# A change to a kernel

A Trainium2 kernel in raw Bass for eight cores. Each change is traced through the code before it is run; then its result is given, and at the end why.

## The inputs

From the reference program:

~~~python
D_MODEL = 1024
BATCH = 16
SEQ = 4096
DEPTH = 2
DEC_BATCH = 8
DEC_SEQ = 64
PAST_LEN = 4096
D_MIX = D_MODEL
POOL_WIDTH = D_MIX // 2
POOL_GROUPS = 4
POOL_GROUP_DIM = POOL_WIDTH // POOL_GROUPS
POOL_WINDOWS = (2, 4, 8, 16)
POOL_KEEP = max(POOL_WINDOWS) - 1
SGU_WIDTH = D_MIX - POOL_WIDTH
SGU_HEADS = 4
SGU_HEAD_DIM = SGU_WIDTH // SGU_HEADS
SGU_CHUNK = 128
D_IN = POOL_WIDTH + 2 * SGU_WIDTH
D_FF = 4 * D_MODEL
N_MOD = 6
EPS = 1e-6
def setup_inputs(seed: int = 0) -> dict:
    key = jax.random.key(seed)
    ks = jax.random.split(key, 20)
    f32 = jnp.float32
    nrm = lambda k, shape: jax.random.normal(k, shape, f32)
    return {
        "x_prompt": nrm(ks[0], (BATCH, SEQ, D_MODEL)),
        "x_sample": nrm(ks[1], (DEC_BATCH, DEC_SEQ, D_MODEL)),
        "state_pool": nrm(ks[2], (DEPTH, DEC_BATCH, POOL_KEEP, POOL_WIDTH)),
        "c_prompt": nrm(ks[3], (BATCH, D_MODEL)),
        "c_sample": nrm(ks[4], (DEC_BATCH, D_MODEL)),
        "w_ada": nrm(ks[5], (DEPTH, D_MODEL, N_MOD * D_MODEL)) * (0.5 * D_MODEL ** -0.5),
        "b_ada": nrm(ks[6], (DEPTH, N_MOD * D_MODEL)) * 0.02,
        "norm_mix_g": 1.0 + 0.05 * nrm(ks[7], (DEPTH, D_MODEL)),
        "w_in": nrm(ks[8], (DEPTH, D_MODEL, D_IN)) * D_MODEL ** -0.5,
        "w_pool": nrm(ks[9], (DEPTH, POOL_GROUPS, POOL_GROUP_DIM, POOL_GROUP_DIM)) * POOL_GROUP_DIM ** -0.5,
        "pool_scale": 1.0 + 0.1 * nrm(ks[10], (DEPTH, POOL_WIDTH)),
        "v_norm_g": 1.0 + 0.05 * nrm(ks[11], (DEPTH, SGU_WIDTH)),
        "v_norm_b": 0.02 * nrm(ks[12], (DEPTH, SGU_WIDTH)),
        "w_spatial": nrm(ks[13], (DEPTH, SGU_HEADS, SGU_CHUNK, SGU_CHUNK)) * SGU_CHUNK ** -0.5,
        "b_spatial": 1.0 + 0.1 * nrm(ks[14], (DEPTH, SGU_HEADS, SGU_CHUNK)),
        "w_out": nrm(ks[15], (DEPTH, D_MIX, D_MODEL)) * D_MIX ** -0.5,
        "norm_ffn_g": 1.0 + 0.05 * nrm(ks[16], (DEPTH, D_MODEL)),
        "w_ff1": nrm(ks[17], (DEPTH, D_MODEL, D_FF)) * D_MODEL ** -0.5,
        "w_ff2": nrm(ks[18], (DEPTH, D_FF, D_MODEL)) * D_FF ** -0.5,
        "final_norm_g": 1.0 + 0.05 * nrm(ks[19], (D_MODEL,)),
    }
~~~

## The kernel

This version passes the check below. Parts that the changes do not touch are left out, as marked.

~~~python
import numpy as np
from contextlib import ExitStack
import concourse.bass as bass
import concourse.mybir as mybir
from concourse.bass_utils import run_bass_kernel_spmd
F32 = mybir.dt.float32
BF16 = mybir.dt.bfloat16
AF = mybir.ActivationFunctionType
ALU = mybir.AluOpType
NCORES = 8
D = 1024
KD = 8
DEPTH = 2
SEQ = 4096
DEC = 64
NTOK = 2 * SEQ + DEC
TILE = 1024
TILEW = TILE + 64
SUB = 512
EPS = 1e-6
RING = 5
NTI = 8
NTL = NTI * DEPTH
NBANK = 8
NNF = 3
NRF = 2
POOL_W = (2, 4, 8, 16)
C_C = 0
C_BADA = 24
C_GMIX = 120
C_GFFN = 136
C_GFIN = 152
C_PSC = 160
C_GV = 168
C_BV = 176
C_INV = 184
NSMALL = 248
class Sub:
    def __init__(self, ti, s):
# ... lines 40 to 43 left out
        else:
# ... lines 45 to 48 left out
            self.g0 = self.b * SEQ + t0
        self.cn = min(128, self.n)
        self.nch = self.n // self.cn
def subs_of(ti):
    return [Sub(ti, s) for s in range(3 if ti == NTI - 1 else 2)]
# ... lines 54 to 71 left out
NORM_NO = {key: n for n, key in enumerate(norm_order())}
NORM_AT = list(norm_order())
H_NO = {key: n for n, key in enumerate(k for k in NORM_AT if k[2])}
def fin_no(i, s):
    if i // DEPTH == NTI - 1 and s:
        return 2 * (i // DEPTH) + 3 - s
    return 2 * (i // DEPTH) + s
def build_nc():
    nc = bass.Bass("TRN2", target_bir_lowering=False)
    dt_in = lambda n, s: nc.dram_tensor(n, s, F32, kind="ExternalInput").ap()
    dt_out = lambda n, s: nc.dram_tensor(n, s, F32, kind="ExternalOutput").ap()
    x_fm = dt_in("x_fm", [128, KD, NTOK])
    smallp_d = dt_in("smallp", [128, NSMALL])
    bsrow_d = dt_in("bsrow", [DEPTH, 512])
    gbrow_d = dt_in("gbrow", [DEPTH, 1024])
    maskt_d = dt_in("maskt", [128, 128])
    wspT_d = dt_in("wspT", [128, DEPTH * 4 * 128])
    wpool_d = dt_in("wpool_l", [128, DEPTH * 4 * 128])
    statein_d = dt_in("statein", [128, DEPTH * 4 * 16])
    w_ada = dt_in("w_ada", [DEPTH, D, 6 * D])
    w_in = dt_in("w_in", [DEPTH, D, 1536])
    w_out = dt_in("w_out", [DEPTH, D, D])
    w_ff1 = dt_in("w_ff1", [DEPTH, D, 4 * D])
    w_ff2 = dt_in("w_ff2", [DEPTH, 4 * D, D])
    y_fm = dt_out("y_fm", [128, KD, NTOK])
    pool_out = dt_out("pool_out", [128, 3 * DEPTH * 4 * 16])
    vout = dt_out("vout", [DEPTH, DEC, 512])
    wo_fold = nc.dram_tensor("wo_fold", [DEPTH, 2, 128, 4096], BF16).ap()
    with ExitStack() as es:
        sb = lambda n, s, d: es.enter_context(nc.sbuf_tensor(n, s, d))
        sem = lambda n: es.enter_context(nc.semaphore(n))
        xs = [sb("xs%d" % j, [128, KD, SUB], F32) for j in range(3)] + [sb("xs3", [128, KD, DEC], F32)]
        h = sb("h", [128, KD, TILEW], BF16)
        Z = sb("Z", [128, 16 * TILEW], BF16)
        hid = Z[:, :].rearrange("p (f t) -> p f t", f=16)
        yab = Z[:, 0:8 * TILEW].rearrange("p (k t) -> p k t", k=8)
        u_t = Z[:, 8 * TILEW:12 * TILEW].rearrange("p (k t) -> p k t", k=4)
        n_t = Z[:, 12 * TILEW:12 * TILEW + 2048].rearrange("p (c n) -> p c n", c=4)
        sf = [sb("sf%d" % j, [128, SUB], F32) for j in range(4)]
        sums = [[sb("sums%d%d" % (j, q), [128, SUB], BF16) for q in range(2)] for j in range(2)]
        rs = [sb("rs%d" % j, [128, SUB], F32) for j in range(2)]
        nf = [sb("nf%d" % j, [128, SUB], F32) for j in range(NNF)]
        rf = [sb("rf%d" % j, [128, SUB], F32) for j in range(NRF)]
        sgu = sb("sgu", [128, SUB], F32)
        vg = [sb("vg%d" % j, [128, 512], F32) for j in range(4)]
        a_sub = sb("a_sub", [128, 4, 32 + SUB], F32)
        pa = sb("pa", [128, 16 + SUB], F32)
        pb = sb("pb", [128, 16 + SUB], F32)
        fix16 = sb("fix16", [128, 16], F32)
        st6 = sb("st6", [128, 4, 6], F32)
        mv = sb("mv", [128, 4, 2], F32)
        sd = sb("sd", [128, 4], F32)
        ring = [sb("ring%d" % j, [128, 4096], BF16) for j in range(RING)]
        smallp = sb("smallp_sb", [128, NSMALL], F32)
        scb = sb("scb", [128, KD, 3], BF16)
        mod = sb("mod", [128, DEPTH, 48, 3], F32)
        gm1 = sb("gm1", [128, DEPTH, KD, 3], F32)
        gm2 = sb("gm2", [128, DEPTH, KD, 3], F32)
        WT = sb("WT", [128, DEPTH * 4, 128], BF16)
        maskb = sb("maskb", [128, 128], BF16)
        Bt = sb("Bt", [128, DEPTH * 4, 128], F32)
        wpool = sb("wpool", [128, DEPTH * 4, 128], BF16)
        wpraw = xs[2][:, 2:4, :]
        statein = sb("statein_sb", [128, DEPTH, 4, 16], F32)
        halo = sb("halo", [128, DEPTH, 4, 16], F32)
        halo_s = sb("halo_s", [128, DEPTH, 4, 16], F32)
        ones = sb("ones", [128, 128], BF16)
        ps = [es.enter_context(nc.psum_tensor("ps%d" % i, [128, 512], F32)) for i in range(8)]
        WTraw = Z[:, 0:1024].rearrange("p (a t) -> p a t", t=128)
        bsr = [xs[2][:, l, :] for l in range(DEPTH)]
        bank_full = [sem("bank_full%d" % b) for b in range(NBANK)]
        bank_free = [sem("bank_free%d" % b) for b in range(NBANK)]
        ring_full = [sem("ring_full%d" % j) for j in range(RING)]
        x_in = [[sem("x_in%d%d" % (j, k)) for k in range(KD)] for j in range(4)]
        y_out = [[sem("y_out%d%d" % (j, k)) for k in range(KD)] for j in range(4)]
        small_in, state_in, bs_in = sem("small_in"), sem("state_in"), sem("bs_in")
        wsp_in, wpool_in = sem("wsp_in"), sem("wpool_in")
        wpool_done, fold_stored = sem("wpool_done"), sem("fold_stored")
        ones_done, wt_done, bt_done, scb_done = sem("ones_done"), sem("wt_done"), sem("bt_done"), sem("scb_done")
        gm_done = sem("gm_done")
        sq_done, sum_step = sem("sq_done"), sem("sum_step")
        rs_inv, nf_done, h_done, fin_done = sem("rs_inv"), sem("nf_done"), sem("h_done"), sem("fin_done")
        halo_in, halo_out = sem("halo_in"), sem("halo_out")
        pad_done, pool_step, d_done, fix_step = sem("pad_done"), sem("pool_step"), sem("d_done"), sem("fix_step")
        st_done, mv_done = sem("st_done"), sem("mv_done")
        sd_ln, sd_inv = sem("sd_ln"), sem("sd_inv")
        n_done, yb_done, hid_done = sem("n_done"), sem("yb_done"), sem("hid_done")
        gb_loaded, gb_step, gb_done = sem("gb_loaded"), sem("gb_step"), sem("gb_done")
        pool_stored = [[sem("pool_stored%d%d" % (b, l)) for l in range(DEPTH)] for b in range(3)]
        v_stored = sem("v_stored")
        G = {}
        F1_NO = {}
        FREES = []
        FOLD_AT = {}
        def bank(key):
            G[key] = len(G)
            return G[key] % NBANK, G[key] // NBANK
        def full(key):
            return bank_full[G[key] % NBANK], G[key] // NBANK + 1
        def evicted(key):
            return bank_free[G[key] % NBANK], G[key] // NBANK + 1
        def col(c):
            return smallp[:, c:c + 1]
        def sub_no(i, s):
            return 2 * i + s + (1 if i == NTL - 1 else 0)
        def chunks_before(i, s):
            n = 4 * (2 * i + min(s, 2))
            return n + (1 if i == NTL - 1 else 0)
        def tensor_program(e):
            count = {"block": 0, "f1": 0}
            def block_ready(kk):
                i = count["block"]
                count["block"] += 1
                e.wait_ge(ring_full[i % RING], 16 * (i // RING + 1))
                return ring[i % RING][:, :].rearrange("p (k n) -> p k n", k=kk)
            def block_freed(key, at=None):
                if at is None:
                    FREES.append(key)
                else:
                    FREES.insert(at, key)
            def bank_ready(key):
                b, nb = bank(key)
                if nb:
                    e.wait_ge(bank_free[b], nb)
                return b
            def spatial_bias(l):
                b = bank_ready(("bt", l))
                for hh in range(4):
                    ins = e.matmul(ps[b][:, hh * 128:(hh + 1) * 128], ones[:, :], WT[:, l * 4 + hh, :], start=True, stop=True)
                ins.then_inc(bank_full[b], 1)
            def ada_block(l, j):
                blk = block_ready(8)
                b = bank_ready(("ada", l, j))
                for m in range(4):
                    for k in range(KD):
                        ins = e.matmul(ps[b][:, m * 3:m * 3 + 3], blk[:, k, m * 128:(m + 1) * 128], scb[:, k, :],
                                       start=k == 0, stop=k == KD - 1)
                ins.then_inc(bank_full[b], 1)
                block_freed(("ada", l, j))
            def stats(i, sub, which):
                n, no = sub.n, NORM_NO[(i, sub.s, which)]
                b = bank_ready(("st", i, sub.s, which))
                for q in range(2):
                    e.wait_ge(sum_step, 3 * (2 * no + q + 1))
                    ins = e.matmul(ps[b][:, :n], ones[:, :], sums[no % 2][q][:, :n], start=q == 0, stop=q == 1)
                ins.then_inc(bank_full[b], 1)
            def pool_in(i, sub, blk):
                for g in range(4):
                    b = bank_ready(("a", i, sub.s, g))
                    for k in range(KD):
                        ins = e.matmul(ps[b][:, :sub.n], blk[:, k, g * 128:(g + 1) * 128], h[:, k, sub.c0:sub.c0 + sub.n],
                                       start=k == 0, stop=k == KD - 1)
                    ins.then_inc(bank_full[b], 1)
            def gate_u(i, sub, blk):
                for m in range(4):
                    b = bank_ready(("u", i, sub.s, m))
                    for k in range(KD):
                        ins = e.matmul(ps[b][:, :sub.n], blk[:, k, m * 128:(m + 1) * 128], h[:, k, sub.c0:sub.c0 + sub.n],
                                       start=k == 0, stop=k == KD - 1)
                    ins.then_inc(bank_full[b], 1)
            def gate_v(i, sub, blk, c):
                t = sub.c0 + c * sub.cn
                b = bank_ready(("v", i, sub.s, c))
                for k in range(KD):
                    if c == 0:
                        e.wait_ge(h_done, 8 * H_NO[(i, sub.s, 1)] + k + 1)
                    ins = e.matmul(ps[b][0:sub.cn, :], h[:, k, t:t + sub.cn], blk[:, k, :], start=k == 0, stop=k == KD - 1)
                ins.then_inc(bank_full[b], 1)
            def spatial(i, sub):
                l, cn = i % DEPTH, sub.cn
                e.wait_ge(n_done, chunks_before(i, sub.s) + sub.nch)
                for hh in range(4):
                    b = bank_ready(("sp", i, sub.s, hh))
                    for c in range(sub.nch):
                        ins = e.matmul(ps[b][:, c * cn:(c + 1) * cn], n_t[0:cn, c, hh * 128:(hh + 1) * 128],
                                       WT[0:cn, l * 4 + hh, 0:cn], start=True, stop=True)
                    ins.then_inc(bank_full[b], 1)
            def fold(l, half, blk):
                for g in range(4):
                    b = bank_ready(("wo", l, half, g))
                    e.matmul(ps[b][:, :], wpool[:, l * 4 + g, :], blk[:, g, :], start=True, stop=True).then_inc(bank_full[b], 1)
            def out_proj(i, sub, m, blk):
                if m == 0:
                    e.wait_ge(d_done, 4 * (sub_no(i, sub.s) + 1))
                    e.wait_ge(yb_done, 4 * (sub_no(i, sub.s) + 1))
                if i < DEPTH and m % 4 == 0:
                    for g in range(4):
# ... lines 259 to 265 left out
            def ff_up(i, half, sub, fc, blk):
                b = bank_ready(("f1", i, half, sub.s, fc))
                F1_NO[(i, half, sub.s, fc)] = count["f1"]
                count["f1"] += 1
                c = fc % 4 * 128
                for k in range(KD):
                    if half == 0 and fc == 0:
                        e.wait_ge(h_done, 8 * H_NO[(i, sub.s, 2)] + k + 1)
                    ins = e.matmul(ps[b][:, :sub.n], blk[:, k, c:c + 128], h[:, k, sub.c0:sub.c0 + sub.n],
                                   start=k == 0, stop=k == KD - 1)
                ins.then_inc(bank_full[b], 1)
            def ff_down(i, half, sub, m, blk):
                if m == 0:
                    e.wait_ge(hid_done, F1_NO[(i, half, sub.s, 15)] + 1)
                b = bank_ready(("f2", i, half, sub.s, m))
                c = m % 2 * 128
                for fc in range(16):
                    ins = e.matmul(ps[b][:, :sub.n], blk[:, fc, c:c + 128], hid[:, fc, sub.c0:sub.c0 + sub.n],
                                   start=fc == 0, stop=fc == 15)
                ins.then_inc(bank_full[b], 1)
# ... lines 286 to 291 left out
            for i in range(NTL):
                ti, l = divmod(i, DEPTH)
                subs = subs_of(ti)
                A, B, C = subs[0], subs[1], (subs[2] if len(subs) > 2 else None)
# ... lines 296 to 320 left out
                if C:
                    gate_v(i, C, bV, 0)
                    pool_in(i, C, bA)
                    gate_u(i, C, bU)
                block_freed(("v", i, subs[-1].s, subs[-1].nch - 1), 4 if i == 0 else None)
                block_freed(("a", i, subs[-1].s, 3), 6 if i == 0 else None)
                block_freed(("u", i, subs[-1].s, 3))
# ... lines 328 to 424 left out
        def scalar_program(e):
            count = {"nf": 0, "rf": 0, "sq": 0}
            def table(name):
                e.preload_act_table_set(name)
            def square(i, sub, which, k):
                n, no = sub.n, count["sq"]
                count["sq"] += 1
                if k % 4 == 0 and no:
                    e.wait_ge(sum_step, 3 * (no // 4))
                if which == 2:
                    e.wait_ge(*evicted(("o", i, sub.s, k)))
                elif which == 1 and i % DEPTH == 0:
                    e.wait_ge(x_in[sub.xj][k], 16 if sub.sample else 16 * (sub.q // 3 + 1))
                else:
                    e.wait_ge(*evicted(("f2", i - which, 1, sub.s, k)))
                e.activation(out=sf[k % 4][:, :n], in_=xs[sub.xj][:, k, :n], func=AF.Square).then_inc(sq_done, 1)
            def root(i, sub, which):
                no, n = NORM_NO[(i, sub.s, which)], sub.n
                if no >= 2:
                    j, s, w = NORM_AT[no - 2]
                    if w:
                        e.wait_ge(nf_done, 8 * (H_NO[(j, s, w)] + 1))
                    else:
                        e.wait_ge(fin_done, 8 * (fin_no(j, s) + 1))
                key = ("st", i, sub.s, which)
                b, r = G[key] % NBANK, rs[no % 2]
                e.wait_ge(*full(key))
                e.activation(out=r[:, :n], in_=ps[b][:, :n], func=AF.Ln, bias=EPS, scale=1.0 / D).then_inc(bank_free[b], 1)
                e.wait_ge(*evicted(key))
                e.activation(out=r[:, :n], in_=r[:, :n], func=AF.Exp, scale=-0.5).then_inc(rs_inv, 1)
            def affine(i, sub, which, k):
                l, n, no = i % DEPTH, sub.n, count["nf"]
                gm, j0 = (gm1, 0) if which == 1 else (gm2, 24)
                count["nf"] += 1
                if k == 0:
                    if i < DEPTH:
                        e.wait_ge(gm_done, 2 * l + which)
                        e.wait_ge(*evicted(("ada", l, j0 // 4 + 1)))
                        e.wait_ge(*evicted(("ada", l, j0 // 4)))
                    if which == 2:
                        e.wait_ge(*full(("u", i, sub.s, 3)))
                    elif i > 0 and not (sub.sample and i == NTL - 2):
                        e.wait_ge(*full(("f1", i - 1, 1, sub.s, 15)))
                e.wait_ge(nf_done, no + 1)
                e.activation(out=h[:, k, sub.c0:sub.c0 + n], in_=nf[no % NNF][:, :n], func=AF.Identity,
                             bias=mod[:, l, j0 + k, sub.b:sub.b + 1], scale=gm[:, l, k, sub.b:sub.b + 1]).then_inc(h_done, 1)
            def pool_in(i, sub, g):
                b = G[("a", i, sub.s, g)] % NBANK
                if g == 0:
                    e.wait_ge(halo_in, sub_no(i, sub.s) + 1)
                e.wait_ge(*full(("a", i, sub.s, g)))
                e.activation(out=a_sub[:, g, 32:32 + sub.n], in_=ps[b][:, :sub.n], func=AF.Identity).then_inc(bank_free[b], 1)
            def gate_u(i, sub):
                for m in range(4):
                    b = G[("u", i, sub.s, m)] % NBANK
                    e.wait_ge(*full(("u", i, sub.s, m)))
                    e.activation(out=u_t[:, m, sub.c0:sub.c0 + sub.n], in_=ps[b][:, :sub.n], func=AF.Gelu).then_inc(bank_free[b], 1)
            def gate_v(i, sub, c):
                if c == 0:
                    if sub_no(i, sub.s):
                        e.wait_ge(n_done, chunks_before(i, sub.s))
                    if i == NTL - 1 and sub.s == 0:
                        e.wait_ge(v_stored, 16)
                b = G[("v", i, sub.s, c)] % NBANK
                e.wait_ge(*full(("v", i, sub.s, c)))
                e.activation(out=vg[c][0:sub.cn, :], in_=ps[b][0:sub.cn, :], func=AF.Gelu).then_inc(bank_free[b], 1)
            def gate_root(i, sub):
                no = sub_no(i, sub.s)
                e.wait_ge(mv_done, chunks_before(i, sub.s) + sub.nch)
                e.activation(out=sd[0:sub.cn, 0:sub.nch], in_=mv[0:sub.cn, 0:sub.nch, 1], func=AF.Ln, bias=EPS).then_inc(sd_ln, 1)
                e.wait_ge(sd_ln, no + 1)
                e.activation(out=sd[0:sub.cn, 0:sub.nch], in_=sd[0:sub.cn, 0:sub.nch], func=AF.Exp, scale=-0.5).then_inc(sd_inv, 1)
            def fold(l, half):
                j = FOLD_AT[(l, half)] % RING
                for g in range(4):
                    key = ("wo", l, half, g)
                    b = G[key] % NBANK
                    e.wait_ge(*full(key))
                    e.activation(out=ring[j][:, g * 512:(g + 1) * 512], in_=ps[b][:, :], func=AF.Identity).then_inc(bank_free[b], 1)
            def ff_relu(i, half, sub, fc):
                no = count["rf"]
                count["rf"] += 1
                b = G[("f1", i, half, sub.s, fc)] % NBANK
                if no >= NRF:
                    e.wait_ge(hid_done, no - NRF + 1)
                e.wait_ge(*full(("f1", i, half, sub.s, fc)))
                e.activation(out=rf[no % NRF][:, :sub.n], in_=ps[b][:, :sub.n], func=AF.Relu).then_inc(bank_free[b], 1)
            table("silu_and_others")
            e.wait_ge(small_in, 16)
            e.activation(out=scb[:, :, :], in_=smallp[:, C_C:C_C + 24].rearrange("p (k b) -> p k b", b=3),
                         func=AF.Silu).then_inc(scb_done, 1)
            table("natural_log_exp_and_others")
            first = Sub(0, 0)
            for k in range(KD):
                square(0, first, 1, k)
            root(0, first, 1)
            for k in range(KD):
                affine(0, first, 1, k)
            for k in range(KD):
                square(0, Sub(0, 1), 1, k)
            for i in range(NTL):
                ti, l = divmod(i, DEPTH)
                subs = subs_of(ti)
                A, B, C = subs[0], subs[1], (subs[2] if len(subs) > 2 else None)
                late = l == 0 and ti > 0
                if late:
                    table("gelu_and_others")
                    for k in range(4):
                        square(i, B, 1, k)
                    gate_v(i, A, 0)
                    gate_v(i, A, 1)
                    for k in range(4, 8):
                        square(i, B, 1, k)
                    gate_v(i, A, 2)
                    gate_v(i, A, 3)
                    table("natural_log_exp_and_others")
                    root(i, B, 1)
                    affine(i, B, 1, 0)
                    affine(i, B, 1, 1)
                    gate_root(i, A)
                    for g in range(4):
                        pool_in(i, A, g)
                        if g < 3:
                            affine(i, B, 1, 2 + 2 * g)
                            affine(i, B, 1, 3 + 2 * g)
                else:
                    root(i, B, 1)
                    table("gelu_and_others")
                    gate_v(i, A, 0)
                    gate_v(i, A, 1)
                    affine(i, B, 1, 0)
                    affine(i, B, 1, 1)
                    gate_v(i, A, 2)
                    affine(i, B, 1, 2)
                    affine(i, B, 1, 3)
                    gate_v(i, A, 3)
                    affine(i, B, 1, 4)
                    table("natural_log_exp_and_others")
                    affine(i, B, 1, 5)
                    pool_in(i, A, 0)
                    affine(i, B, 1, 6)
                    pool_in(i, A, 1)
                    affine(i, B, 1, 7)
                    gate_root(i, A)
                    pool_in(i, A, 2)
                    pool_in(i, A, 3)
                table("gelu_and_others")
                gate_u(i, A)
                if C:
                    for k in range(KD):
                        square(i, C, 1, k)
                for c in range(4):
                    gate_v(i, B, c)
                table("natural_log_exp_and_others")
                if C:
                    root(i, C, 1)
                pool_in(i, B, 0)
                pool_in(i, B, 1)
                gate_root(i, B)
                pool_in(i, B, 2)
                pool_in(i, B, 3)
                if C:
                    for k in range(KD):
                        affine(i, C, 1, k)
                table("gelu_and_others")
                gate_u(i, B)
                if C:
                    gate_v(i, C, 0)
                    for g in range(4):
                        pool_in(i, C, g)
                    gate_u(i, C)
                table("natural_log_exp_and_others")
                if C:
                    gate_root(i, C)
                if i < DEPTH:
                    fold(l, 0)
                    fold(l, 1)
                for k in range(KD):
                    square(i, A, 2, k)
                root(i, A, 2)
                for k in range(KD):
                    affine(i, A, 2, k)
                for k in range(KD):
                    square(i, B, 2, k)
                for fc in range(12):
                    ff_relu(i, 0, A, fc)
                    if fc == 3:
                        root(i, B, 2)
                    if fc == 4:
                        affine(i, B, 2, 0)
                    if 4 <= fc < 11:
                        affine(i, B, 2, fc - 3)
                if C:
                    for k in range(KD):
                        square(i, C, 2, k)
                for fc in range(12):
                    ff_relu(i, 0, B, fc)
                    if C and fc == 1:
                        root(i, C, 2)
                    if C and 2 <= fc < 10:
                        affine(i, C, 2, fc - 2)
                if C:
                    for fc in range(12):
                        ff_relu(i, 0, C, fc)
                for sub in subs:
                    for fc in range(12, 16):
                        ff_relu(i, 0, sub, fc)
                if late:
                    last = Sub(ti - 1, 1)
                    for k in range(KD):
                        square(i - 1, last, 0, k)
                    root(i - 1, last, 0)
                ahead = l == 1 and ti + 1 < NTI
                nxt = Sub(ti + 1, 0) if ahead else None
                for fb in range(4):
                    for sub in subs:
# ... lines 641 to 669 left out
        def vector_program(e):
            count = {"nf": 0, "fix": 0}
            def modulation(l, j):
                key = ("ada", l, j)
                b = G[key] % NBANK
                e.wait_ge(*full(key))
                c = C_BADA + l * 48 + j * 4
                e.tensor_tensor(out=mod[:, l, j * 4:j * 4 + 4, :], in0=ps[b][:, 0:12].rearrange("p (j b) -> p j b", b=3),
                                in1=smallp[:, c:c + 4].unsqueeze(2).to_broadcast([128, 4, 3]), op=ALU.add).then_inc(bank_free[b], 1)
            def norm_scale(l, which):
                gm, j0, c = (gm1, 8, C_GMIX + l * 8) if which == 1 else (gm2, 32, C_GFFN + l * 8)
                e.wait_ge(*evicted(("ada", l, j0 // 4)))
                e.wait_ge(*evicted(("ada", l, j0 // 4 + 1)))
                e.scalar_tensor_tensor(out=gm[:, l, :, :], in0=mod[:, l, j0:j0 + 8, :], scalar=1.0,
                                       in1=smallp[:, c:c + 8].unsqueeze(2).to_broadcast([128, 8, 3]), op0=ALU.add,
                                       op1=ALU.mult).then_inc(gm_done, 1)
            def sum_up(i, sub, which, k):
                if k % 4 == 0:
# ... lines 688 to 693 left out
                if k % 4 == 3:
                    if no >= 2:
                        j, s, w = NORM_AT[no - 2]
                        e.wait_ge(*full(("st", j, s, w)))
                    out = sums[no % 2][k // 4]
                else:
                    out = sf[0]
                e.tensor_tensor(out=out[:, :n], in0=sf[0][:, :n], in1=sf[k % 4][:, :n], op=ALU.add).then_inc(sum_step, 1)
            def norm_rows(i, sub, which, k):
                n, no, f = sub.n, NORM_NO[(i, sub.s, which)], count["nf"]
                count["nf"] += 1
                e.wait_ge(rs_inv, no + 1)
                if f >= NNF:
                    e.wait_ge(h_done, f - NNF + 1)
                e.tensor_tensor(out=nf[f % NNF][:, :n], in0=xs[sub.xj][:, k, :n], in1=rs[no % 2][:, :n],
                                op=ALU.mult).then_inc(nf_done, 1)
            def norm_final(i, sub, k):
                n, no, x = sub.n, NORM_NO[(i, sub.s, 0)], xs[sub.xj]
                e.wait_ge(rs_inv, no + 1)
                e.scalar_tensor_tensor(out=x[:, k, :n], in0=x[:, k, :n], scalar=col(C_GFIN + k), in1=rs[no % 2][:, :n],
                                       op0=ALU.mult, op1=ALU.mult).then_inc(fin_done, 1)
            def halo_before(i, sub):
                l, no = i % DEPTH, 4 * sub_no(i, sub.s)
                if no:
                    e.wait_ge(d_done, no)
                    e.wait_ge(halo_out, no // 4)
                if sub.sample:
                    e.wait_ge(state_in, 16)
                    e.tensor_copy(out=a_sub[:, :, 16:32], in_=statein[:, l, :, :]).then_inc(halo_in, 1)
                elif sub.start:
                    e.memset(a_sub[:, :, 16:32], 0.0).then_inc(halo_in, 1)
                else:
                    e.tensor_copy(out=a_sub[:, :, 16:32], in_=halo[:, l, :, :]).then_inc(halo_in, 1)
            def halo_after(i, sub):
                l = i % DEPTH
                if sub.s == 0 and i // DEPTH == 4:
                    e.wait_ge(pool_stored[0][l], 16)
                keep = halo_s if sub.sample else halo
                e.tensor_copy(out=keep[:, l, :, :], in_=a_sub[:, :, sub.n + 16:sub.n + 32]).then_inc(halo_out, 1)
            def pooling(i, sub, g):
                n, w = sub.n, 16 + sub.n
                dd = yab[:, g, sub.c0:sub.c0 + n]
                row, fin, size = a_sub[:, g, :], (pa, pb)[g % 2], POOL_W[g]
                done = 4 * sub_no(i, sub.s) + g
                e.wait_ge(*evicted(("a", i, sub.s, g)))
                if done:
                    e.wait_ge(d_done, done)
                else:
                    e.wait_ge(pad_done, 1)
                if g == 0:
                    e.tensor_tensor(out=fin[:, 1:w], in0=row[:, 17:16 + w], in1=row[:, 16:15 + w], op=ALU.add).then_inc(pool_step, 1)
                else:
                    e.tensor_tensor_scan(fin[:, 0:w], row[:, 16:16 + w], row[:, 16 - size:16 + w - size], 0.0, ALU.add,
                                         ALU.subtract).then_inc(pool_step, 1)
                e.wait_ge(pool_step, done + 1)
                a = row[:, 16:16 + w]
                diff = e.scalar_tensor_tensor(out=dd, in0=fin[:, 16:w], scalar=1.0 / POOL_W[g], in1=a[:, 16:w],
                                              op0=ALU.mult, op1=ALU.subtract)
                if sub.start:
                    diff.then_inc(fix_step, 1)
                    e.tensor_tensor(out=fix16[:, 0:15], in0=fin[:, 16:31],
                                    in1=smallp[:, C_INV + g * 16:C_INV + g * 16 + 15], op=ALU.mult).then_inc(fix_step, 1)
                    count["fix"] += 2
                    e.wait_ge(fix_step, count["fix"])
                    e.tensor_tensor(out=dd[:, 0:15], in0=fix16[:, 0:15], in1=a[:, 16:31], op=ALU.subtract).then_inc(d_done, 1)
                else:
                    diff.then_inc(d_done, 1)
            def gate_stats(i, sub, c):
                cn, no = sub.cn, chunks_before(i, sub.s)
                e.wait_ge(*evicted(("v", i, sub.s, c)))
                e.bn_stats(st6[0:cn, c, :], vg[c][0:cn, :]).then_inc(st_done, 1)
                e.wait_ge(st_done, no + c + 1)
                e.bn_aggr(mv[0:cn, c, :], st6[0:cn, c, :]).then_inc(mv_done, 1)
            def gate_norm(i, sub):
                l, cn, no = i % DEPTH, sub.cn, sub_no(i, sub.s)
                e.wait_ge(sd_inv, no + 1)
                if sub.s:
                    e.wait_ge(*full(("sp", i, sub.s - 1, 3)))
                for c in range(sub.nch):
                    e.tensor_scalar(n_t[0:cn, c, :], vg[c][0:cn, :], mv[0:cn, c, 0:1], sd[0:cn, c:c + 1], ALU.subtract,
                                    ALU.mult).then_inc(n_done, 1)
            def gate_result(i, sub):
                l, cn = i % DEPTH, sub.cn
                e.wait_ge(n_done, chunks_before(i, sub.s) + 1)
                e.tensor_scalar(vg[0][0:cn, :], vg[0][0:cn, :], mv[0:cn, 0, 0:1], sd[0:cn, 0:1], ALU.subtract,
                                ALU.mult).then_inc(gb_step, 1)
                e.wait_ge(gb_step, 2 * l + 1)
                e.wait_ge(gb_loaded, 32 * (l + 1))
                e.tensor_tensor(out=vg[0][0:cn, :], in0=vg[0][0:cn, :], in1=pa[0:cn, 0:512], op=ALU.mult).then_inc(gb_step, 1)
                e.wait_ge(gb_step, 2 * l + 2)
                e.tensor_tensor(out=vg[0][0:cn, :], in0=vg[0][0:cn, :], in1=pb[0:cn, 0:512], op=ALU.add).then_inc(gb_done, 1)
            def spatial(i, sub, hh):
                l, n, cn, nch = i % DEPTH, sub.n, sub.cn, sub.nch
                b = G[("sp", i, sub.s, hh)] % NBANK
                done = 4 * sub_no(i, sub.s) + hh
                if done:
                    e.wait_ge(yb_done, done)
                e.wait_ge(*full(("sp", i, sub.s, hh)))
                e.scalar_tensor_tensor(out=sgu[:, :n].rearrange("p (c t) -> p c t", c=nch),
                                       in0=ps[b][:, :n].rearrange("p (c t) -> p c t", c=nch), scalar=col(C_GV + l * 4 + hh),
                                       in1=Bt[:, l * 4 + hh, 0:cn].unsqueeze(1).to_broadcast([128, nch, cn]),
                                       op0=ALU.mult, op1=ALU.add).then_inc(bank_free[b], 1)
                e.wait_ge(*evicted(("sp", i, sub.s, hh)))
                e.wait_ge(*evicted(("u", i, sub.s, hh)))
                e.tensor_tensor(out=yab[:, 4 + hh, sub.c0:sub.c0 + n], in0=sgu[:, :n], in1=u_t[:, hh, sub.c0:sub.c0 + n],
                                op=ALU.mult).then_inc(yb_done, 1)
            def residual(key, sub, m, gate):
                n, x, l = sub.n, xs[sub.xj], key[1] % DEPTH
                b = G[key] % NBANK
                if key[1] < DEPTH:
                    e.wait_ge(*evicted(("ada", l, (gate + m) // 4)))
                e.wait_ge(*full(key))
                e.scalar_tensor_tensor(out=x[:, m, :n], in0=ps[b][:, :n], scalar=mod[:, l, gate + m, sub.b:sub.b + 1],
                                       in1=x[:, m, :n], op0=ALU.mult, op1=ALU.add).then_inc(bank_free[b], 1)
            def mixed(i, sub, m):
                residual(("o", i, sub.s, m), sub, m, 16)
            def channel(i, half, sub, m):
                residual(("f2", i, half, sub.s, m), sub, m, 40)
            def ff_square(i, half, sub, fc):
                no = F1_NO[(i, half, sub.s, fc)]
                e.wait_ge(*evicted(("f1", i, half, sub.s, fc)))
                e.tensor_tensor(out=hid[:, fc, sub.c0:sub.c0 + sub.n], in0=rf[no % NRF][:, :sub.n], in1=rf[no % NRF][:, :sub.n],
                                op=ALU.mult).then_inc(hid_done, 1)
            def spatial_weights():
                e.wait_ge(wsp_in, 32)
                e.tensor_tensor(out=WT[:, :, :], in0=WTraw, in1=maskb[:, :].unsqueeze(1).to_broadcast([128, DEPTH * 4, 128]),
                                op=ALU.mult).then_inc(wt_done, 1)
            def spatial_bias(l):
                b = G[("bt", l)] % NBANK
                e.wait_ge(bs_in, 32)
                e.wait_ge(*full(("bt", l)))
                for hh in range(4):
                    e.scalar_tensor_tensor(out=Bt[:, l * 4 + hh, :], in0=ps[b][:, hh * 128:(hh + 1) * 128],
                                           scalar=col(C_BV + l * 4 + hh), in1=bsr[l][:, hh * 128:(hh + 1) * 128],
                                           op0=ALU.mult, op1=ALU.add).then_inc(bt_done, 1)
                e.wait_ge(bt_done, 4 * (l + 1))
                e.memset(fix16[:, :], 0.0).then_inc(bank_free[b], 1)
            e.memset(ones[:, :], 1.0).then_inc(ones_done, 1)
            e.memset(a_sub[:, :, 0:16], 0.0).then_inc(pad_done, 1)
            e.wait_ge(small_in, 16)
            first = Sub(0, 0)
            for k in range(KD):
                sum_up(0, first, 1, k)
            for j in range(4):
                modulation(0, j)
            norm_scale(0, 1)
            for k in range(KD):
                norm_rows(0, first, 1, k)
            for k in range(KD):
                sum_up(0, Sub(0, 1), 1, k)
            for i in range(NTL):
                ti, l = divmod(i, DEPTH)
                subs = subs_of(ti)
                A, B, C = subs[0], subs[1], (subs[2] if len(subs) > 2 else None)
                late = l == 0 and ti > 0
                halo_before(i, A)
                if late:
                    for k in range(KD):
                        sum_up(i, B, 1, k)
                    for c in range(4):
                        gate_stats(i, A, c)
                    for k in range(KD):
                        norm_rows(i, B, 1, k)
                else:
                    for c in range(4):
                        norm_rows(i, B, 1, 2 * c)
                        norm_rows(i, B, 1, 2 * c + 1)
                        gate_stats(i, A, c)
                if i == 0:
                    spatial_weights()
                    e.wait_ge(wpool_in, 16)
                    for a in range(DEPTH * 4):
                        e.tensor_scalar(wpool[:, a, :], wpraw[:, a // 4, a % 4 * 128:(a % 4 + 1) * 128], col(C_PSC + a), None,
                                        ALU.mult).then_inc(wpool_done, 1)
                    modulation(0, 4)
                    modulation(0, 5)
                pooling(i, A, 0)
                gate_norm(i, A)
                for g in range(1, 4):
                    pooling(i, A, g)
                halo_after(i, A)
                halo_before(i, B)
                if C:
                    for k in range(KD):
                        sum_up(i, C, 1, k)
                if i == 0:
                    spatial_bias(0)
                    spatial_bias(1)
                for hh in range(4):
                    spatial(i, A, hh)
                for c in range(4):
                    gate_stats(i, B, c)
                pooling(i, B, 0)
                gate_norm(i, B)
                if C:
                    for k in range(KD):
                        norm_rows(i, C, 1, k)
                for g in range(1, 4):
                    pooling(i, B, g)
                halo_after(i, B)
                if C:
                    halo_before(i, C)
                    gate_stats(i, C, 0)
                    for g in range(4):
                        pooling(i, C, g)
                    halo_after(i, C)
                if i == 0:
                    for j in range(6, 10):
                        modulation(0, j)
                    norm_scale(0, 2)
                for hh in range(4):
                    spatial(i, B, hh)
                if C:
                    gate_norm(i, C)
                for m in range(8):
                    mixed(i, A, m)
                    if m > 1:
                        sum_up(i, A, 2, m - 1)
                sum_up(i, A, 2, 7)
                mixed(i, B, 0)
                for k in range(KD):
                    norm_rows(i, A, 2, k)
                    if k in (2, 4, 6):
                        mixed(i, B, k // 2)
                mixed(i, B, 4)
                sum_up(i, B, 2, 1)
                if C:
                    for hh in range(4):
                        spatial(i, C, hh)
                for m in range(5, 8):
                    mixed(i, B, m)
                    sum_up(i, B, 2, m - 3)
                for k in range(5, 8):
                    sum_up(i, B, 2, k)
                if C:
                    gate_result(i, C)
                    for m in range(8):
                        mixed(i, C, m)
                for fc in range(12):
                    if fc == 4:
                        norm_rows(i, B, 2, 0)
                    if 4 <= fc < 11:
                        norm_rows(i, B, 2, fc - 3)
                    ff_square(i, 0, A, fc)
                if C:
                    for k in range(KD):
                        sum_up(i, C, 2, k)
                for fc in range(12):
                    if C and 2 <= fc < 10:
                        norm_rows(i, C, 2, fc - 2)
                    ff_square(i, 0, B, fc)
                if C:
                    for fc in range(12):
                        ff_square(i, 0, C, fc)
                for sub in subs:
# ... lines 949 to 1025 left out
        def gpsimd_program(e):
            count = {"block": 0}
            def load(src, kk):
                i = count["block"]
                count["block"] += 1
                if i >= RING:
                    key = FREES[i - RING]
                    e.wait_ge(*full(key))
                    if key[0] == "o" and key[1] < DEPTH:
                        e.wait_ge(fold_stored, 32 * key[1] + 32)
                e.dma_start(out=ring[i % RING][:, :].rearrange("p (k n) -> p k n", k=kk), in_=src).then_inc(ring_full[i % RING], 16)
            def load_k(w, l, i):
                load(w[l, :, i * 512:(i + 1) * 512].rearrange("(k p) n -> p k n", p=128), 8)
            def load_f2(l, half, mb):
                load(w_ff2[l, half * 2048:(half + 1) * 2048, mb * 256:(mb + 1) * 256].rearrange("(f p) n -> p f n", p=128), 16)
# ... lines 1041 to 1091 left out
        def sync_program(e):
            def x_load(q, k):
                t = (q // 8) * SEQ + (q % 8) * SUB
                e.dma_start(out=xs[q % 3][:, k, :], in_=x_fm[:, k, t:t + SUB]).then_inc(x_in[q % 3][k], 16)
            def y_store(i, sub, k):
                e.wait_ge(fin_done, 8 * fin_no(i, sub.s) + k + 1)
                e.dma_start(out=y_fm[:, k, sub.g0:sub.g0 + sub.n], in_=xs[sub.xj][:, k, 0:sub.n]).then_inc(y_out[sub.xj][k], 16)
            def swap(i, sub):
                for k in range(KD):
                    y_store(i, sub, k)
                if sub.q + 3 < 2 * NTI:
                    for k in range(KD):
                        e.wait_ge(y_out[sub.xj][k], 16 * (sub.q // 3 + 1))
                        x_load(sub.q + 3, k)
            def pool_store(i, sub):
                l = i % DEPTH
                keep = halo_s if sub.sample else halo
                po = pool_out.rearrange("p (b l g c) -> p b l g c", b=3, l=DEPTH, g=4)[:, sub.b, l, :, :]
                e.wait_ge(halo_out, sub_no(i, sub.s) + 1)
                e.dma_start(out=po, in_=keep[:, l, :, :]).then_inc(pool_stored[sub.b][l], 16)
            def fold_store(l):
                for half in range(2):
                    for g in range(4):
                        e.wait_ge(*evicted(("wo", l, half, g)))
                    e.dma_start(out=wo_fold[l, half], in_=ring[FOLD_AT[(l, half)] % RING][:, :]).then_inc(fold_stored, 16)
# ... lines 1117 to 1133 left out
            for i in range(NTL):
                ti, l = divmod(i, DEPTH)
                subs = subs_of(ti)
                for sub in subs:
                    if sub.end:
                        pool_store(i, sub)
                    if sub.sample:
                        e.wait_ge(d_done, 4 * (sub_no(i, 2) + 1))
                        e.dma_start(out=pa[0:DEC, 0:512], in_=gbrow_d[l:l + 1, 0:512].partition_broadcast(DEC)).then_inc(gb_loaded, 16)
                        e.dma_start(out=pb[0:DEC, 0:512], in_=gbrow_d[l:l + 1, 512:1024].partition_broadcast(DEC)).then_inc(gb_loaded, 16)
                        e.wait_ge(gb_done, l + 1)
                        e.dma_start(out=vout[l, :, :], in_=vg[0][0:DEC, :]).then_inc(v_stored, 16)
                if i == 1:
                    fold_store(1)
# ... lines 1148 to 1169 left out
def _fm(v, nchunk):
    return np.ascontiguousarray(v.reshape(nchunk, 128).T)
def kernel(x_prompt, x_sample, state_pool, c_prompt, c_sample, w_ada, b_ada, norm_mix_g, w_in,
# ... lines 1173 to 1175 left out
    A = lambda a: np.ascontiguousarray(np.asarray(a, dtype=f32))
# ... lines 1177 to 1200 left out
    for i in range(NCORES):
        xt = np.concatenate([x_prompt[2 * i], x_prompt[2 * i + 1], x_sample[i]], axis=0)
        x_fm = np.ascontiguousarray(xt.reshape(NTOK, KD, 128).transpose(2, 1, 0))
        sp = shared_small.copy()
        cs = np.stack([c_prompt[2 * i], c_prompt[2 * i + 1], c_sample[i]], axis=0)
        sp[:, C_C:C_C + 24] = cs.reshape(3, KD, 128).transpose(2, 1, 0).reshape(128, 24)
        st = np.zeros((128, DEPTH, 4, 16), f32)
        st[:, :, :, 1:16] = state_pool[:, i].reshape(DEPTH, 15, 4, 128).transpose(3, 0, 2, 1)
        in_maps.append({
            "x_fm": x_fm, "smallp": sp, "bsrow": bsrow, "gbrow": gbrow, "maskt": maskt, "wspT": wspT,
            "wpool_l": wpool_l, "statein": np.ascontiguousarray(st.reshape(128, -1)),
            "w_ada": w_ada, "w_in": w_in, "w_out": w_out, "w_ff1": w_ff1, "w_ff2": w_ff2,
# ... lines 1213 to 1234 left out
~~~

## The check

Each version is built for the chip and then run in the instruction-level simulator with its race detector on. The run must end, and the outputs must be finite and agree with the reference within bounds. A version can fail by a data race, a semaphore race, a deadlock, NaN or inf, wrong values, a read of memory that it has not written, or a refusal by the build. The simulator fills memory that was never written with NaN and refuses most reads of bytes that still belong to an earlier tile. The race detector takes semaphore waits and drains, with what follows from them, as order. Queue order serves between TensorE's matmuls and transposes, except in the row-tile case below; on another engine it does not order a compute instruction's write after an earlier compute instruction's read, whatever the distance. It also counts as data races, when nothing orders them, two engines on one PSUM bank and 32-partition quadrant, reads included; two matmuls from different row tiles of one tiling mode into one bank and quadrant; and two Pool instructions in which different Q7 cores both read or both write the same 16 partitions, the cores being counted from each operand's start partition. A wait on an engine's compute instruction covers its earlier compute instructions. Most reads of SBUF or PSUM bytes last written under another tensor's name are refused, padding included.

## Change 1, to the kernel above

~~~diff
--- before.py
+++ after.py
@@ -121,6 +121,7 @@
         st6 = sb("st6", [128, 4, 6], F32)
         mv = sb("mv", [128, 4, 2], F32)
         sd = sb("sd", [128, 4], F32)
+        shift = sb("shift", [128, 4], F32)
         ring = [sb("ring%d" % j, [128, 4096], BF16) for j in range(RING)]
         smallp = sb("smallp_sb", [128, NSMALL], F32)
         scb = sb("scb", [128, KD, 3], BF16)
@@ -154,7 +155,7 @@
         halo_in, halo_out = sem("halo_in"), sem("halo_out")
         pad_done, pool_step, d_done, fix_step = sem("pad_done"), sem("pool_step"), sem("d_done"), sem("fix_step")
         st_done, mv_done = sem("st_done"), sem("mv_done")
-        sd_ln, sd_inv = sem("sd_ln"), sem("sd_inv")
+        sd_ln, sd_inv, shift_done = sem("sd_ln"), sem("sd_inv"), sem("shift_done")
         n_done, yb_done, hid_done = sem("n_done"), sem("yb_done"), sem("hid_done")
         gb_loaded, gb_step, gb_done = sem("gb_loaded"), sem("gb_step"), sem("gb_done")
         pool_stored = [[sem("pool_stored%d%d" % (b, l)) for l in range(DEPTH)] for b in range(3)]
@@ -501,6 +502,14 @@
                     b = G[key] % NBANK
                     e.wait_ge(*full(key))
                     e.activation(out=ring[j][:, g * 512:(g + 1) * 512], in_=ps[b][:, :], func=AF.Identity).then_inc(bank_free[b], 1)
+            def gate_norm(i, sub):
+                cn = sub.cn
+                e.wait_ge(shift_done, sub_no(i, sub.s) + 1)
+                if sub.s:
+                    e.wait_ge(*full(("sp", i, sub.s - 1, 3)))
+                for c in range(sub.nch):
+                    e.activation(out=n_t[0:cn, c, :], in_=vg[c][0:cn, :], func=AF.Identity, bias=shift[0:cn, c:c + 1],
+                                 scale=sd[0:cn, c:c + 1]).then_inc(n_done, 1)
             def ff_relu(i, half, sub, fc):
                 no = count["rf"]
                 count["rf"] += 1
@@ -547,6 +556,7 @@
                         if g < 3:
                             affine(i, B, 1, 2 + 2 * g)
                             affine(i, B, 1, 3 + 2 * g)
+                    gate_norm(i, A)
                 else:
                     root(i, B, 1)
                     table("gelu_and_others")
@@ -567,6 +577,7 @@
                     affine(i, B, 1, 7)
                     gate_root(i, A)
                     pool_in(i, A, 2)
+                    gate_norm(i, A)
                     pool_in(i, A, 3)
                 table("gelu_and_others")
                 gate_u(i, A)
@@ -582,6 +593,7 @@
                 pool_in(i, B, 1)
                 gate_root(i, B)
                 pool_in(i, B, 2)
+                gate_norm(i, B)
                 pool_in(i, B, 3)
                 if C:
                     for k in range(KD):
@@ -596,6 +608,7 @@
                 table("natural_log_exp_and_others")
                 if C:
                     gate_root(i, C)
+                    gate_norm(i, C)
                 if i < DEPTH:
                     fold(l, 0)
                     fold(l, 1)
@@ -764,14 +777,11 @@
                 e.bn_stats(st6[0:cn, c, :], vg[c][0:cn, :]).then_inc(st_done, 1)
                 e.wait_ge(st_done, no + c + 1)
                 e.bn_aggr(mv[0:cn, c, :], st6[0:cn, c, :]).then_inc(mv_done, 1)
-            def gate_norm(i, sub):
-                l, cn, no = i % DEPTH, sub.cn, sub_no(i, sub.s)
+            def gate_shift(i, sub):
+                cn, no = sub.cn, sub_no(i, sub.s)
                 e.wait_ge(sd_inv, no + 1)
-                if sub.s:
-                    e.wait_ge(*full(("sp", i, sub.s - 1, 3)))
-                for c in range(sub.nch):
-                    e.tensor_scalar(n_t[0:cn, c, :], vg[c][0:cn, :], mv[0:cn, c, 0:1], sd[0:cn, c:c + 1], ALU.subtract,
-                                    ALU.mult).then_inc(n_done, 1)
+                e.scalar_tensor_tensor(out=shift[0:cn, 0:sub.nch], in0=mv[0:cn, 0:sub.nch, 0], scalar=-1.0, in1=sd[0:cn, 0:sub.nch],
+                                       op0=ALU.mult, op1=ALU.mult).then_inc(shift_done, 1)
             def gate_result(i, sub):
                 l, cn = i % DEPTH, sub.cn
                 e.wait_ge(n_done, chunks_before(i, sub.s) + 1)
@@ -867,9 +877,8 @@
                                         ALU.mult).then_inc(wpool_done, 1)
                     modulation(0, 4)
                     modulation(0, 5)
-                pooling(i, A, 0)
-                gate_norm(i, A)
-                for g in range(1, 4):
+                gate_shift(i, A)
+                for g in range(4):
                     pooling(i, A, g)
                 halo_after(i, A)
                 halo_before(i, B)
@@ -883,8 +892,8 @@
                     spatial(i, A, hh)
                 for c in range(4):
                     gate_stats(i, B, c)
+                gate_shift(i, B)
                 pooling(i, B, 0)
-                gate_norm(i, B)
                 if C:
                     for k in range(KD):
                         norm_rows(i, C, 1, k)
@@ -904,7 +913,7 @@
                 for hh in range(4):
                     spatial(i, B, hh)
                 if C:
-                    gate_norm(i, C)
+                    gate_shift(i, C)
                 for m in range(8):
                     mixed(i, A, m)
                     if m > 1:
~~~

### Trace

1. The diff, in order.
 - `shift = sb("shift", [128, 4], F32)`: a new SBUF tensor, 16 bytes per partition.
 - `shift_done`: a new semaphore.
 - Scalar gains `gate_norm`. It waits on `shift_done`, and for `sub.s` on `full(("sp", i, sub.s - 1, 3))`. It reads `vg[c]`, `shift` and `sd`, writes `n_t` and increments `n_done`.
 - Four scalar call sites are added: after the last `pool_in(i, A, g)` (late), between `pool_in(i, A, 2)` and `pool_in(i, A, 3)` (not late), between `pool_in(i, B, 2)` and `pool_in(i, B, 3)`, and after `gate_root(i, C)`.
 - Vector `gate_norm` becomes `gate_shift`, which waits on `sd_inv`, reads `mv` and `sd`, writes `shift` and increments `shift_done`.
 - Vector call sites: A's moves before `pooling(i, A, 0)`, B's before `pooling(i, B, 0)`, and C's stays in place.

2. Space. The printed tensors sum to 207200 bytes: 51200 xs, 17408 h, 34816 Z, 40960 ring and 62816 for the rest. With `shift` the total is 207216, against about 208 KiB. The gap of about 5,600 exceeds 5 KiB. The semaphores number roughly 130 of the 256 on the core, of which some are reserved.

3. Operands. `scalar_tensor_tensor` takes `mv[0:cn, 0:nch, 0]` (step 2) and `sd[0:cn, 0:nch]`, both fp32 [cn, nch], and both starting at partition 0. The quadrants are therefore equal, so the hang rule for two SBUF inputs does not apply. The activation takes [cn, 1] fp32 bias and scale pointers, as `affine` does. The Trainium skill says an ACTIVATE computes func(scale·in + bias), so the result is vg·sd + (−mean·sd), the old value up to fp32 rounding. `Identity` is already used under both the gelu and the log tables in this program.

4. Counts of `shift_done`. `gate_shift` runs once per sub, in the order A, B, then C where present. At i=0, A gives 1 and B gives 2. At i=7 the waits are 15 and 16. At i=14 `sub_no` is 28, 29, 30, so the waits are 29, 30, 31. At i=15 `sub_no` is 31, 32, 33, so they are 32, 33, 34. Every wait equals its own increment. `n_done` has one incrementing engine, as before: at i=15, `chunks_before(15, 0)` = 4·30+1 = 121, and 14 full layers of 8 plus 9 at i=14 make 121.

5. Does scalar see finished inputs? `vg[c]` is written by scalar's own `gate_v`, and queue order alone does not make that visible. The chain is: `gate_v` increments `bank_free`; `gate_stats` waits on `evicted(("v", ...))`; `mv_done`; `gate_root`; `sd_inv`; `gate_shift`; `shift_done`; then `e.wait_ge(shift_done, sub_no(i, sub.s) + 1)`. This covers `vg`, `sd` and `shift`. On vector, `mv` is covered by `mv_done` leading to `sd_inv`.

6. Is the next `gate_root` write to `sd` ordered after scalar's own earlier reads of `sd`? Same-engine order would not serve. `gate_v` at c=0 has `e.wait_ge(n_done, chunks_before(i, sub.s))`, which for B at i=0 is 4 and for A at i=1 is 8. That is every earlier `gate_norm` chunk, and it precedes the next `gate_root`. The same wait guards the rewrite of `vg`. Vector's read of `sd` in `gate_shift` came before `shift_done`, so it is in the same chain.

7. Is `shift` rewritten under a reader? The next `gate_shift` waits on the next `sd_inv`, whose `gate_root` follows that `n_done` wait. `mv` and `st6` are rewritten by `gate_stats`, which waits on `evicted(v)`; that activation also follows the `n_done` wait, which follows `shift_done`, hence the old `mv` read. All three are closed.

8. `n_t` lies in `Z` and overlaps `hid` rows 12 and 13. The writer is now scalar; the previous users are vector's `ff_square` and the tensor engine's `ff_down` reads. Take i=2, A: before `gate_shift`, vector has issued the layer i−1 `channel` residuals, each with `e.wait_ge(*full(key))` on its f2 group. Lines 949 to 1025 hold those calls and are left out, but vector's old `gate_norm` sat at practically the same place in vector's order, with only `pooling(i, A, 0)` between. That pooling waits on a-evictions and on its own results, so it supplied no f2 order. Whatever ordered vector at that point passes to scalar through `shift_done`.
 In the other direction, `ff_square` at fc 12 writes over scalar's `n_t`. Vector's `spatial` waits on `full(sp)`, and the tensor engine's `spatial` waits on `n_done`, so both the reads and the scalar writes are ordered before it.

9. `n_t` between subs. B's write must follow the reads of `spatial(A)`; `full(("sp", i, 0, 3))` is kept on scalar. C waits on B's. A of the next layer follows vector's `spatial` of the last sub. Vector lost its own copies of these waits, but `spatial(i, A, 3)` and `spatial(i, B, 3)` hold the same ones earlier in its queue.

10. `gate_result` writes `vg[0]`, which scalar reads. It waits on `n_done` at `chunks_before + 1`; C has one chunk, so the read has finished. At i=15, `gate_v` of A also waits for `v_stored`, which is after `gb_done`, so the `sd` and `mv` reads in `gate_result` are covered.

11. Could scalar now block a producer that it needs?
 - Late A: `gate_shift` needs B's eight `norm_rows`, which need `affine`; all eight precede `gate_norm(i, A)`.
 - Not late: the affines precede `gate_root` as well.
 - B: `gate_root(i, B)` already waits for all of B's `gate_stats`, which vector issues after `spatial(A)`. So `full(sp A, 3)` is already met, and only `gate_shift` stands between.
 - C: vector must finish `spatial(B)` first. B's `n_t` and `u_t` come earlier on scalar.

12. Layer 0, A is tighter. Vector runs `spatial_weights`, the wpool scaling, `modulation(0, 4)` and `modulation(0, 5)` before `gate_shift`, while `pool_in(0, A, 3)` and `gate_u(0, A)` now wait behind it. Does the tensor engine need those evictions before ada 5? Lines 296 to 320 are left out. The printed `block_freed(..., 4)` and `block_freed(..., 6)` place V at ring block 4 and A at 6, and the appended U follows; inserting at those positions fits ada blocks at 5 and 7, consumed before U. Scalar already stopped at `gate_v(0, B, 0)` on `n_done` 4, so only a3 and u0 to u3 are newly held. A stall would need a bank claimed eight groups after a3 before ada 5, and the inserted positions point against that. The removed `pooling(i, A, 0)` predecessor even drops one wait.

13. Weighing. The riskiest new access is scalar's `n_t` write over `hid` bytes. It is closed by `e.wait_ge(shift_done, sub_no(i, sub.s) + 1)`, which carries vector's earlier waits. The reuse of `sd` is closed by the `n_done` wait in `gate_v`. The remaining doubt is the unseen tensor order at layer 0. The forecast is that the version should pass.

Verdict before the run: it passes the check (chance of passing: 88 in 100).

### Result

The version passed the check. It also gave the right result on a Trainium2 chip.

## Why change 1 passed

A near version deadlocked:

~~~text
DeadlockException: Deadlock detected!
simulate(): machine quiescent with 5 timeline(s) still parked — deadlock:
  Core 0: DVE waits for ACT, ACT waits for DVE.
  Core 0: DVE is stuck at I-37264 (EventSemaphore, just before kernel.py:721): h_done (Sem201) is 74 and must be >= 75. ACT I-29197 (Activation, kernel.py:470) would add 1, but comes 9 instructions after I-29188, where ACT is stuck; 469 more instructions would add to it.
[cut]
~~~

From that version to this one:

~~~diff
--- before.py
+++ after.py
@@ -552,5 +552,4 @@
                     affine(i, B, 1, 1)
                     gate_root(i, A)
-                    gate_norm(i, A)
                     for g in range(4):
                         pool_in(i, A, g)
@@ -558,4 +557,5 @@
                             affine(i, B, 1, 2 + 2 * g)
                             affine(i, B, 1, 3 + 2 * g)
+                    gate_norm(i, A)
                 else:
                     root(i, B, 1)
~~~

The place most easily broken is the late branch, where scalar now waits for vector through `shift_done` while vector waits for scalar through `h_done`. Vector issues all eight `norm_rows(i, B, 1, k)` before `gate_shift(i, A)`, and `e.wait_ge(h_done, f - NNF + 1)` with `NNF = 3` makes row 5 need the affine of row 2. This version places `gate_norm(i, A)` after the loop holding affines 2 to 7, so scalar feeds every row first.

The near version put it straight after `gate_root(i, A)`, with only affines 0 and 1 issued. At i=2, nine finished norms give 72 and two affines make 74. Row 5 has f=77 and needs 75, matching "74 and must be >= 75". I-29188 is likely the `shift_done` wait. That wait, four `n_t` activations, the three instructions of `pool_in(i, A, 0)` and the `nf_done` wait are nine instructions, so I-29197 is `affine(i, B, 1, 2)`. Queue order, read in the code and confirmed by the message, decides it.

The data order holds too: `shift_done` covers `vg`, `sd` and `shift`. The `n_done` wait in the next `gate_v` precedes their rewriting (for a sample, `gate_result` waits on `n_done` itself before it rewrites `vg[0]`), and the `full(("sp", ...))` wait moved to scalar with the `n_t` writes.

The trace in hindsight. The forecast was right. Step 11 decided it, with "all eight precede `gate_norm(i, A)`", though it did not work out the row-5 wait.

Step 8's "so it supplied no f2 order" is false as a deduction: `evicted(("a", ...))` carries scalar's wait on `full(a)`, and so the tensor work before that group. Scalar itself makes that wait before `gate_norm(i, A)`, so nothing is lost.

Step 12's "even drops one wait" is false: `pooling(0, A, 0)` makes at least three (a-eviction, `pad_done`, `pool_step`), and a fourth on `fix_step` if `sub.start` holds.

Steps 8 and 12 rested on left-out lines; the pass settles the layer-0 stall and the reuse of `Z` for the simulator, and the chip run gave the right result.

To carry over. When a step of a chain moves to another engine, list what the answering engine must still issue before its reply, and check that the new wait stands behind every instruction feeding that work, counting ring depth such as `NNF`.
